# A change to a kernel

A Trainium2 kernel in raw Bass. Each change is traced through the code before it is run; then its result is given, and at the end why.

## The inputs

From the reference program:

~~~python
D_MODEL = 1024
BATCH = 1
SEQ = 128
DEPTH = 2
DEC_BATCH = 1
DEC_SEQ = 128
PAST_LEN = 128
GRID_W = 64
N_MIXERS = 2
N_ATTN_LAYERS = (DEPTH + N_MIXERS - 1) // N_MIXERS
N_CONV_LAYERS = DEPTH // N_MIXERS
N_HEADS = 8
HEAD_DIM = 64
V_DIM = 2 * HEAD_DIM
ROPE_THETA = 10000.0
Q_BLOCK = 128
CONV_WIDTH = 31
N_EXPERTS = 16
N_GROUPS = 4
EXPERTS_PER_GROUP = N_EXPERTS // N_GROUPS
TOP_K = 2
D_EXPERT = 512
EPS = 1e-6
kernel_name = 'hybrid_diffattn_conformer_moe_prefix_dit_step'
_drawn_inputs = setup_inputs
def setup_inputs(seed: int = 0) -> dict:
    key = jax.random.key(seed)
    ks = list(jax.random.split(key, 40))
    def nrm(i, shape, scale):
        return jax.random.normal(ks[i], shape, jnp.float32) * scale
    D = D_MODEL
    return {
        'x_prompt': nrm(0, (BATCH, SEQ, D), 1.0),
        'x_sample': nrm(1, (DEC_BATCH, DEC_SEQ, D), 1.0),
        'cache_k': nrm(2, (DEC_BATCH, N_ATTN_LAYERS, PAST_LEN, N_HEADS, 2 * HEAD_DIM), 1.0),
        'cache_v': nrm(3, (DEC_BATCH, N_ATTN_LAYERS, PAST_LEN, N_HEADS, V_DIM), 1.0),
        'c': nrm(4, (DEC_BATCH, D), 1.0),
        'c_ctx': nrm(5, (D,), 1.0),
        'norm1_g': 1.0 + nrm(6, (DEPTH, D), 0.02),
        'norm2_g': 1.0 + nrm(7, (DEPTH, D), 0.02),
        'ada_w': nrm(8, (DEPTH, D, 6 * D), 0.5 * D ** -0.5),
        'ada_b': nrm(9, (DEPTH, 6 * D), 0.01),
        'attn_w_qkv': nrm(10, (N_ATTN_LAYERS, D, 3 * D), D ** -0.5),
        'attn_w_o': nrm(11, (N_ATTN_LAYERS, D, D), D ** -0.5),
        'attn_lambda_q1': nrm(12, (N_ATTN_LAYERS, HEAD_DIM), 0.1),
        'attn_lambda_k1': nrm(13, (N_ATTN_LAYERS, HEAD_DIM), 0.1),
        'attn_lambda_q2': nrm(14, (N_ATTN_LAYERS, HEAD_DIM), 0.1),
        'attn_lambda_k2': nrm(15, (N_ATTN_LAYERS, HEAD_DIM), 0.1),
        'attn_subln_g': 1.0 + nrm(16, (N_ATTN_LAYERS, V_DIM), 0.02),
        'conv_w_pw1': nrm(17, (N_CONV_LAYERS, D, 2 * D), D ** -0.5),
        'conv_b_pw1': nrm(18, (N_CONV_LAYERS, 2 * D), 0.01),
        'conv_w_dw': nrm(19, (N_CONV_LAYERS, CONV_WIDTH, D), CONV_WIDTH ** -0.5),
        'conv_b_dw': nrm(20, (N_CONV_LAYERS, D), 0.01),
        'conv_ln_g': 1.0 + nrm(21, (N_CONV_LAYERS, D), 0.02),
        'conv_ln_b': nrm(22, (N_CONV_LAYERS, D), 0.01),
        'conv_w_pw2': nrm(23, (N_CONV_LAYERS, D, D), D ** -0.5),
        'conv_b_pw2': nrm(24, (N_CONV_LAYERS, D), 0.01),
        'router_w': nrm(25, (D, N_EXPERTS), D ** -0.5),
        'router_bias': nrm(26, (N_EXPERTS,), 0.01),
        'moe_w_gate': nrm(27, (DEPTH, N_EXPERTS, D, D_EXPERT), D ** -0.5),
        'moe_w_up': nrm(28, (DEPTH, N_EXPERTS, D, D_EXPERT), D ** -0.5),
        'moe_w_down': nrm(29, (DEPTH, N_EXPERTS, D_EXPERT, D), D_EXPERT ** -0.5),
        'final_norm_g': 1.0 + nrm(30, (D,), 0.02),
    }
def setup_inputs(seed=0):
    import zlib
    import numpy as np
    out = dict(_drawn_inputs(seed))
    spreads = {}
    factors = {'norm1_g': 2.8,
     'attn_lambda_q2': 8.396,
     'attn_subln_g': 3.379,
     'conv_b_pw1': 18.183,
     'conv_b_dw': 11.588,
     'conv_ln_g': 10.573,
     'conv_ln_b': 30.456,
     'conv_b_pw2': 8.0,
     'final_norm_g': 7.506,
     'cache_k': 8.0,
     'cache_v': 8.0}
    for name, (base, spread) in spreads.items():
        noise = np.random.default_rng([zlib.crc32(name.encode()), seed]).standard_normal(out[name].shape)
        drawn = base * np.exp(spread * noise) if base else spread * noise
        out[name] = jnp.asarray(drawn.astype(out[name].dtype))
    for name, factor in factors.items():
        out[name] = (out[name] * factor).astype(out[name].dtype)
    return out
~~~

## The kernel

This version passes the check below. Parts that the changes do not touch are left out, as marked.

~~~python
from contextlib import ExitStack
import numpy as np
import concourse.bass as bass
from concourse import mybir
F32 = mybir.dt.float32
F32R = mybir.dt.float32r
I32 = mybir.dt.int32
ALU = mybir.AluOpType
ACT = mybir.ActivationFunctionType
AX = mybir.AxisListType.X
P = 128
D = 1024
DC = D // P
T = 128
HT = T // 2
NH = 8
HD = 64
NE = 16
# ... lines 19 to 21 left out
KW = 31
PAD = KW // 2
# ... lines 24 to 28 left out
FAR = 4096.0
# ... lines 30 to 50 stand in the diff
R_ADA = [0, 12]
R_G1 = [24, 26]
R_G2 = [28, 30]
# ... lines 54 to 56 left out
V_BPW1, V_BDW, V_LNG, V_LNB, V_SUB, V_ALL = 0, 16, 24, 32, 40, 41
def constants():
# ... lines 59 to 69 left out
    cols = np.tile(np.arange(grid_w, dtype=np.float32), T // grid_w)
# ... lines 71 to 82 left out
    return 6 * e - 2 + (half if e == NE else 2 * kind + half)
# ... lines 84 to 90 stand in the diff
    return sum(b < n for b in SPLIT)
# ... lines 92 to 95 left out
def trunk_kernel(nc, a, y_prompt, y_sample, new_k, new_v):
    ctx = ExitStack()
    with ctx:
        base = 16512
        place = [base]
        def at(name, off, shape, dt=F32):
            return nc.alloc_sbuf_tensor_at(name, shape, dt, offset=off)
# ... lines 103 to 108 left out
        ring = sb("ring", [P, RING, 4, 512])
# ... lines 110 to 115 left out
        mod = at("mod", mod_at, [P, 6, D])
        hT_at = take(8192)
        hT = at("hT", hT_at, [P, DC, 2, T])
# ... lines 119 to 124 stand in the diff
        yl = at("yl", mod_at + 4096, [P, 2, 512], F32R)
# ... lines 126 to 142 left out
        probsT = at("probsT", split_at + 12288, [P, 2, 2, P])
# ... lines 144 to 146 left out
        u_pad = at("u_pad", split_at, [P, DC, 2, T + 2 * PAD])
        conv = at("conv", split_at + 10112, [P, DC, 2, T])
# ... lines 149 to 167 left out
        chan = sb("chan", [P, V_ALL])
        wdw = sb("wdw", [P, DC, KW])
        cond = sb("cond", [P, 2, DC])
        silu_c = sb("silu_c", [P, 2, DC])
# ... lines 172 to 184 left out
        bank = [ctx.enter_context(nc.psum_tensor(f"bank{i}", [P, 512], F32)) for i in range(8)]
        ACC, G, U, DN, X = bank[0:4], bank[4], bank[5], bank[6], bank[7]
        def sem(name):
            return ctx.enter_context(nc.semaphore(name))
        landed = [sem(f"landed{i}") for i in range(RING)]
        pe_used = sem("pe_used")
        hi_done, lo_done = sem("hi_done"), sem("lo_done")
        in_first, in_x, in_vec = sem("in_first"), sem("in_x"), sem("in_vec")
        in_cache_k, in_cache_v, in_wdw = sem("in_cache_k"), sem("in_cache_v"), sem("in_wdw")
        out_kv, out_y = sem("out_kv"), sem("out_y")
        act_chain, dve_chain = sem("act_chain"), sem("dve_chain")
# ... lines 196 to 201 stand in the diff
        hT_mm, hT_act, hT_dve = sem("hT_mm"), sem("hT_act"), sem("hT_dve")
        x_mix, x_add, x_moe = sem("x_mix"), sem("x_add"), sem("x_moe")
        qkv_c, qkv_l, roped = sem("qkv_c"), sem("qkv_l"), sem("roped")
        qk_mm, qkT_act, qkT_dve = sem("qk_mm"), sem("qkT_act"), sem("qkT_dve")
        scores_mm, max_done, exp_done = sem("scores_mm"), sem("max_done"), sem("exp_done")
        combined, pT_mm, pT_evac = sem("combined"), sem("pT_mm"), sem("pT_evac")
        pv_mm, o_evac, o_normed, oT_mm, oT_evac = (sem("pv_mm"), sem("o_evac"), sem("o_normed"),
                                                   sem("oT_mm"), sem("oT_evac"))
        sub_ms, sub_rms = sem("sub_ms"), sem("sub_rms")
        wdw_mm, wdw_ready, sig_done, u_done = sem("wdw_mm"), sem("wdw_ready"), sem("sig_done"), sem("u_done")
        pads_zero, conv_dve = sem("pads_zero"), sem("conv_dve")
        sum_mm, centred, squared, var_mm = sem("sum_mm"), sem("centred"), sem("squared"), sem("var_mm")
        var_ready, std_ready, scaled, conv_silu = (sem("var_ready"), sem("std_ready"), sem("scaled"),
                                                   sem("conv_silu"))
# ... lines 216 to 226 left out
        def wait_block(eng, n, i=None):
            v = 16 * (n // RING + 1)
            eng.wait_ge(landed[n % RING], v if i is None else i * 16 + v)
        def high(sc, n, i=None):
            k = split_index(n)
            wait_block(sc, n, i)
            if k >= HI:
                sc.wait_ge(pe_used, lin(i, RING, SPLIT[k - HI] + 1))
            sc.activation(w_hi[:, k % HI, :, :], ring[:, n % RING, :, :], ACT.Copy).then_inc(hi_done, 1)
        def low(ve, n, i=None):
            k = split_index(n)
            ve.wait_ge(hi_done, lin(i, SPLITS, k + 1))
            ve.tensor_tensor(w_lo[n % RING][:, :, :], ring[:, n % RING, :, :], w_hi[:, k % HI, :, :],
                             ALU.subtract).then_inc(lo_done, 1)
        def lin(i, per_i, const):
            return const if i is None else i * per_i + const
        def ada_block(layer, n):
            src = a["ada_w"][layer].rearrange("(p c) n -> p c n", c=DC)
            g, hf = n // 2, n % 2
            return src[:, 4 * hf:4 * hf + 4, g * 512:(g + 1) * 512]
        def qkv_block(n):
            src = a["attn_w_qkv"][0].rearrange("(p c) n -> p c n", c=DC)
            g, hf = n // 2, n % 2
            return src[:, 4 * hf:4 * hf + 4, g * 512:(g + 1) * 512]
        def wo_block(n):
            src = a["attn_w_o"][0].rearrange("(c p) n -> p c n", p=P)
            g, hf = n // 2, n % 2
            return src[:, 4 * hf:4 * hf + 4, g * 512:(g + 1) * 512]
        PW1_ORDER = [0, 2, 1, 3]
        def pw1_block(n):
            src = a["conv_w_pw1"][0].rearrange("(p c) n -> p c n", c=DC)
            g, hf = PW1_ORDER[n // 2], n % 2
            return src[:, 4 * hf:4 * hf + 4, g * 512:(g + 1) * 512]
        def pw2_block(n):
            src = a["conv_w_pw2"][0].rearrange("(c p) n -> p c n", p=P)
            g, hf = n // 2, n % 2
            return src[:, 4 * hf:4 * hf + 4, g * 512:(g + 1) * 512]
# ... lines 264 to 270 left out
        def mixed(dram, t, g):
            return dram[t * HT:(t + 1) * HT, :]
        xp, xl = a["x_prompt"][0], a["x_sample"][0]
        def evac_transposed(copy, ni, t, q):
            src = bank[2 * t + q][:, :]
            if ni % 2:
# ... lines 277 to 282 stand in the diff
                    else (qT, kT)[what][:, 4 * q:4 * q + 4, g, :])
# ... lines 284 to 308 left out
        def _(sp):
            def load(n, src, i=None):
                sp.dma_start(ring[:, n % RING, :, :], src).then_inc(landed[n % RING], 16)
            def free(n, i=None):
                if n >= 0:
                    sp.wait_ge(pe_used, lin(i, RING, n + 1))
            def moe_stream(layer):
                def expert_step(e0, i=None):
                    e = lin(i, 2, e0)
                    for what in ("G0", "G1", "D0", "D1", "U0", "U1"):
                        if (what[0] == "D" and e0 == 0) or (what[0] != "D" and e0 == NE):
                            continue
                        n = BASE_MOE[layer] + expert_place(e0, what)
                        free(n - RING, i)
                        load(n, expert_block(layer, e - 1 if what[0] == "D" else e, what))
                expert_step(0)
                expert_step(1)
                with sp.Fori(0, 6) as i:
                    expert_step(2, i)
                    expert_step(3, i)
                for e0 in range(14, NE + 1):
                    expert_step(e0)
            def overflow(layer):
                sp.wait_ge(routed, 3 * layer + 3)
                n_over = sp.value_load(flag[0:1, 0:1], min_val=0, max_val=1)
                with sp.If(n_over > 0):
                    o = over[layer]
                    for r in range(OVER):
                        with sp.Fori(0, NE) as e:
                            sp.wait_ge(o["dve"], e * OV_DVE + (r * NE * OV_DVE + 1))
                            for j, what in enumerate(("G0", "G1", "U0", "U1", "D0", "D1")):
# ... lines 340 to 370 stand in the diff
                sp.dma_start(mixed(y_sample[0], t, 1), h[HT:P, t, :]).then_inc(out_y, 16)
# ... lines 372 to 374 left out
        def _(pe):
            def row_bcast(out, r, stop):
                return pe.matmul(out, ident[0:R_ALL, r:r + 1].broadcast_to([R_ALL, P]), rows[:, :],
                                 start=True, stop=stop)
            def adaln(layer):
                pe.wait_ge(condT_ready, 4 * layer + 4)
                if layer:
# ... lines 382 to 390 stand in the diff
                                mm = pe.matmul(bank[n % 2][:, :], condT[:, 4 * hf + k, :, :], w[:, k, :],
                                               start=(hf == 0 and k == 0 and part == 0),
# ... lines 393 to 415 stand in the diff
                    for q in range(2):
# ... lines 417 to 423 left out
            def qkv_proj():
                for n in range(6):
                    if n >= 2:
# ... lines 427 to 433 stand in the diff
                                c = 4 * hf + k
                                mm = pe.matmul(bank[4 + 2 * (n % 2) + g][:, :], hT[:, c, g, :],
                                               ring[:, b % RING, k, :], start=(c == 0), stop=(c == DC - 1))
                        mm.then_inc(pe_used, 1)
# ... lines 438 to 467 left out
            def probs_transpose(un):
# ... lines 469 to 472 left out
                for kc in range(g + 1):
                    mm = pe.transpose(bank[un % 2][:, kc * P:(kc + 1) * P],
                                      probs[:, un % 2, kc * P:(kc + 1) * P], ident)
                mm.then_inc(pT_mm, 1)
# ... lines 477 to 488 stand in the diff
                qkv_proj()
                qk_transposes()
# ... lines 491 to 502 stand in the diff
                            hd = 4 * q + k
                            mm = pe.transpose(bank[2 * g + q][:, k * P:(k + 1) * P],
# ... lines 505 to 513 stand in the diff
                                c = 4 * hf + k
                                mm = pe.matmul(bank[4 + 2 * n + t][:, :], oT[:, c, t, :],
                                               ring[:, b % RING, k, :], start=(c == 0), stop=(c == DC - 1))
                        mm.then_inc(pe_used, 1)
            def convolution():
                pe.wait_ge(in_wdw, 16)
                for c in range(DC):
# ... lines 521 to 527 stand in the diff
                    wait_block(pe, b + 1)
                    if n == 3:
                        pe.wait_ge(wdw_ready, 1)
                    for k in range(4):
                        for c in range(DC):
                            mm = pe.matmul(bank[2 * n + k // 2][:, (k % 2) * 256:(k % 2) * 256 + 256],
                                           ring[:, (b + c // 4) % RING, c % 4, k * P:(k + 1) * P],
# ... lines 535 to 541 stand in the diff
                pe.wait_ge(squared, 1)
                for c in range(DC):
# ... lines 544 to 555 stand in the diff
                                c = 4 * hf + k
                                mm = pe.matmul(bank[4 + 2 * n + t][:, :], conv_act[:, c, t, :, :],
                                               ring[:, b % RING, k, :], start=False, stop=(c == DC - 1))
                        mm.then_inc(pe_used, 1)
# ... lines 560 to 573 left out
            def experts(layer):
                eo, b0 = NE * layer, BASE_MOE[layer]
# ... lines 576 to 667 left out
            def overflow(layer):
# ... lines 669 to 712 left out
            pe.transpose(X[:, 0:V_ALL], chan_rows[:, :], ident[0:V_ALL, 0:V_ALL]).then_inc(chan_mm, 1)
# ... lines 714 to 721 stand in the diff
                else:
# ... lines 723 to 734 left out
        def _(sc):
# ... lines 736 to 741 left out
            def evac_hT(ni):
                for q in range(2):
                    sc.wait_ge(hT_mm, 4 * ni + q + 1)
                    evac_transposed(lambda o, i_: sc.activation(o, i_, ACT.Copy), ni, 0, q).then_inc(hT_act, 1)
            def adaln(layer):
# ... lines 747 to 777 stand in the diff
                    sc.wait_ge(qk_mm, m + 1)
                    if QK_ITEMS[m][:2] == (0, 0):
                        sc.wait_ge(roped, 1)
                    sc.activation(qk_target(m), bank[m % 4][:, :], ACT.Copy).then_inc(qkT_act, 1)
                for un in range(2 * NH + 2):
                    if un < 2 * NH:
# ... lines 784 to 790 left out
                        for m in range(2):
                            sc.activation(probs[:, un % 2, m * 256:m * 256 + w],
                                          bank[4 + 2 * (un % 2) + m][:, 0:w], ACT.Exp,
                                          bias=stat[:, 8 + 2 * (un % 2) + m:9 + 2 * (un % 2) + m],
# ... lines 795 to 800 stand in the diff
# ... lines 801 to 803 left out
                        sc.activation(probsT[:, v % 2, 0:v % 2 + 1, :], bank[v % 2][:, 0:w],
                                      ACT.Copy).then_inc(pT_evac, 1)
# ... lines 806 to 812 stand in the diff
                for m in range(4):
                    g, q = m // 2, m % 2
                    sc.wait_ge(oT_mm, m + 1)
                    sc.activation(oT[:, 4 * q:4 * q + 4, :, g * HT:(g + 1) * HT],
                                  bank[m][:, :].rearrange("p (c t i) -> p c t i", c=4, t=2),
                                  ACT.Copy, scale=chan[:, V_SUB:V_SUB + 1]).then_inc(oT_evac, 1)
# ... lines 819 to 830 stand in the diff
                sc.activation(rstd_c[:, :], mean[:, :], ACT.Sqrt).then_inc(std_ready, 1)
                sc.wait_ge(scaled, 1)
                for c in range(DC):
                    sc.activation(conv_act[:, c, :, :, :].rearrange("p t g i -> p g t i"),
                                  conv[:, c, :, :].rearrange("p g (t i) -> p g t i", t=2),
                                  ACT.Silu, bias=chan[:, V_LNB + c:V_LNB + c + 1],
                                  scale=chan[:, V_LNG + c:V_LNG + c + 1]).then_inc(conv_silu, 1)
            def experts(layer):
                eo, b0 = NE * layer, BASE_MOE[layer]
                def high_tokens(e0, i=None):
                    par = e0 % 2
                    sc.wait_ge(gathered, lin(i, 2, eo + e0 + 1))
                    if eo + e0 >= 2:
                        sc.wait_ge(pe_used, lin(i, RING, b0 + (expert_place(e0 - 2, "U1") + 1 if e0 >= 2 else 0)))
# ... lines 845 to 909 left out
            def overflow(layer):
                o = over[layer]
                n_over = sc.value_load(flag[0:1, 0:1], min_val=0, max_val=1)
                with sc.If(n_over > 0):
                    for r in range(OVER):
                        with sc.Fori(0, NE) as e:
                            sc.wait_ge(o["pe"], e * OV_PE + (r * NE * OV_PE + 2))
                            sc.activation(over_g[0:SLOTS, 0, :], G[0:SLOTS, :], ACT.Silu).then_inc(o["act"], 1)
            for dst, src in SMALL:
                sc.dma_start(dst, src).then_inc(in_vec, 16)
            for t in range(2):
                sc.dma_start(x[0:HT, t, :], mixed(xp, t, 0)).then_inc(in_x, 16)
                sc.dma_start(x[HT:P, t, :], mixed(xl, t, 1)).then_inc(in_x, 16)
            sc.dma_start(cache_v_sb[:, :], a["cache_v"][0, 0].rearrange("t h e -> t (h e)")).then_inc(in_cache_v, 16)
            sc.wait_ge(in_first, IN_FIRST)
            sc.activation(silu_c[:, :, :], cond[:, :, :], ACT.Silu).then_inc(cond_silu, 1)
            sc.wait_ge(lam_sums, 2)
            sc.activation(lam[:, 2:4], lam[:, 0:2], ACT.Exp).then_inc(lam_exp, 1)
# ... lines 928 to 937 stand in the diff
# ... lines 938 to 950 left out
# ... lines 951 to 974 stand in the diff
        def _(ve):
            chain = [0]
            def link(ins):
                chain[0] += 1
                ins.then_inc(dve_chain, 1)
                ve.wait_ge(dve_chain, chain[0])
            def adaln(layer):
# ... lines 982 to 985 left out
                for g in range(2):
                    c32 = silu_c[:, g, :].unsqueeze(2).broadcast_to([P, DC, 32])
                    ve.tensor_copy(condT[:, :, 2 * g, :], c32).then_inc(condT_ready, 1)
                    ve.wait_ge(condT_ready, 4 * layer + 2 * g + 1)
# ... lines 990 to 1012 stand in the diff
                ve.wait_ge(rms_ready, ni + 1)
                link(ve.reciprocal(stat[:, 6:8], stat[:, 4:6]))
# ... lines 1015 to 1021 stand in the diff
                    ve.tensor_tensor(h[:, t, :], h[:, t, :], mod[:, 3 * w, :], ALU.add).then_inc(h_ready, 1)
# ... lines 1023 to 1025 left out
            def add_gated(layer, gate):
                for n in range(2):
                    ve.wait_ge(pe_used, BASE_MOE[layer] - 2 + 2 * n)
                    for t in range(2):
                        cols = slice(n * 512, (n + 1) * 512)
                        link(ve.tensor_tensor(h[:, t, cols], bank[4 + 2 * n + t][:, :], mod[:, gate, cols], ALU.mult))
                        ve.tensor_tensor(x[:, t, cols], x[:, t, cols], h[:, t, cols], ALU.add).then_inc(x_mix, 1)
# ... lines 1033 to 1039 stand in the diff
                x1, x2 = qk[:, :, :, 0, :], qk[:, :, :, 1, :]
                cos, sin = (cst[:, c0:c0 + 32].rearrange("p (a f) -> p a f", a=2).unsqueeze(1)
                            .broadcast_to([P, 32, 2, 16]) for c0 in (C_COS, C_SIN))
# ... lines 1043 to 1048 left out
                ve.tensor_tensor(x2, x2, s1, ALU.add).then_inc(roped, 1)
# ... lines 1050 to 1055 left out
                for un in range(2 * NH + 1):
                    if un < 2 * NH:
# ... lines 1058 to 1060 left out
                        for m in range(2):
                            ins = ve.reduce_max(stat[:, 48 + 2 * b + m:49 + 2 * b + m],
# ... lines 1063 to 1080 left out
                ve.wait_ge(o_evac, 2 * NH)
                link(ve.tensor_tensor(o_sq[:, :, :], h[:, :, :], h[:, :, :], ALU.mult))
                link(ve.reduce_sum(stat[:, 16:32], o_sq[:, :, :].rearrange("p g (n e) -> p (g n) e", n=NH), AX))
                ve.tensor_scalar(stat[:, 16:32], stat[:, 16:32], 1.0 / P, EPS, ALU.mult, ALU.add).then_inc(sub_ms, 1)
                ve.wait_ge(sub_rms, 1)
                link(ve.reciprocal(stat[:, 56:72], stat[:, 32:48]))
# ... lines 1087 to 1092 stand in the diff
                  .then_inc(wdw_ready, 1)
                ve.wait_ge(pads_zero, 2)
                for cc in range(DC):
                    q, k = cc // 4, cc % 4
                    ve.wait_ge(sig_done, cc + 1)
                    ve.scalar_tensor_tensor(out=u_pad[:, cc, :, PAD:PAD + T],
                                            in0=bank[4 * q + k // 2][:, (k % 2) * 256:(k % 2) * 256 + 256]
                                            .rearrange("p (g i) -> p g i", g=2),
# ... lines 1101 to 1108 stand in the diff
                ve.tensor_tensor(all_c, all_c, mean[:, :].unsqueeze(1).broadcast_to([P, DC, 2 * T]),
# ... lines 1110 to 1112 left out
                ve.tensor_scalar(mean[:, :], bank[1][:, 0:256], 1.0 / D, EPS, ALU.mult, ALU.add)\
                  .then_inc(var_ready, 1)
                ve.wait_ge(std_ready, 1)
# ... lines 1116 to 1121 stand in the diff
                link(ve.tensor_tensor(scratch, v, top.unsqueeze(2).broadcast_to(shape), ALU.is_equal))
                link(ve.tensor_tensor(scratch, scratch, prio.unsqueeze(1).broadcast_to(shape), ALU.mult))
                link(ve.tensor_reduce(top, scratch, AX, ALU.max))
                link(ve.tensor_tensor(out, scratch, top.unsqueeze(2).broadcast_to(shape), ALU.is_equal))
# ... lines 1126 to 1164 left out
            def experts(layer):
                eo, b0 = NE * layer, BASE_MOE[layer]
# ... lines 1167 to 1239 left out
                for t in range(2):
                    for hf in range(2):
                        cols = slice(hf * 512, (hf + 1) * 512)
# ... lines 1243 to 1247 left out
            def overflow(layer):
                o = over[layer]
                n_over = ve.value_load(flag[0:1, 0:1], min_val=0, max_val=1)
                with ve.If(n_over > 0):
                    ve.memset(over_g[SLOTS:P, 1, :], 0.0).then_inc(o["dve"], 1)
                    for r in range(OVER):
                        with ve.Fori(0, NE) as e:
                            done = [0]
# ... lines 1256 to 1352 left out
~~~

## The check

Each version is built for the chip and then run in the instruction-level simulator with its race detector on. The run must end, and the outputs must be finite and agree with the reference within bounds. A version can fail by a data race, a semaphore race, a deadlock, NaN or inf, wrong values, a read of memory that it has not written, or a refusal by the build. The simulator fills memory that was never written with NaN and refuses most reads of bytes that still belong to an earlier tile. The race detector takes semaphore waits and drains, with what follows from them, as order. Queue order serves between TensorE's matmuls and transposes, except in the row-tile case below; on another engine it does not order a compute instruction's write after an earlier compute instruction's read, whatever the distance. It also counts as data races, when nothing orders them, two engines on one PSUM bank and 32-partition quadrant, reads included; two matmuls from different row tiles of one tiling mode into one bank and quadrant; and two Pool instructions in which different Q7 cores both read or both write the same 16 partitions, the cores being counted from each operand's start partition. A wait on an engine's compute instruction covers its earlier compute instructions. Most reads of SBUF or PSUM bytes last written under another tensor's name are refused, padding included.

## Change 1, to the kernel above

~~~diff
--- before.py
+++ after.py
@@ -30,21 +30,25 @@
 BIG = 1e30
 RING = 12
 HI = 5
-ADA_BLOCKS = 24
+ADA_BLOCKS = 12
 QKV_BLOCKS = 12
 WO_BLOCKS = 4
 PW1_BLOCKS = 8
 PW2_BLOCKS = 4
 MOE_BLOCKS = 96
-MIX0_BLOCKS = ADA_BLOCKS + QKV_BLOCKS + WO_BLOCKS
-MIX1_BLOCKS = ADA_BLOCKS + PW1_BLOCKS + PW2_BLOCKS
-BASE_MIX = [0, MIX0_BLOCKS + MOE_BLOCKS]
-BASE_MOE = [MIX0_BLOCKS, MIX0_BLOCKS + MOE_BLOCKS + MIX1_BLOCKS]
+MIX0_BLOCKS = ADA_BLOCKS + QKV_BLOCKS + ADA_BLOCKS + WO_BLOCKS
+MIX1_BLOCKS = ADA_BLOCKS + PW1_BLOCKS + ADA_BLOCKS + PW2_BLOCKS
+BASE_ADA1 = [0, MIX0_BLOCKS + MOE_BLOCKS]
+BASE_PROJ = [BASE_ADA1[k] + ADA_BLOCKS for k in range(2)]
+BASE_ADA2 = [BASE_PROJ[0] + QKV_BLOCKS, BASE_PROJ[1] + PW1_BLOCKS]
+BASE_OUT = [BASE_ADA2[k] + ADA_BLOCKS for k in range(2)]
+BASE_MOE = [BASE_OUT[0] + WO_BLOCKS, BASE_OUT[1] + PW2_BLOCKS]
+ADA2_BANKS = [(3,), (2, 3)]
+ADA2_STEP = 3
 C_ID, C_ONE, C_TRI, C_SLOT, C_COS, C_SIN, C_PR4, C_PR16 = 0, 128, 256, 384, 512, 544, 576, 580
 C_OVER = 596
 C_FOLD = C_OVER + 64
 C_ALL = C_FOLD + P
-CONV_DVE = DC
 OV_DVE, OV_PE = 18, 5
 QK_ITEMS = [(2, 0, 0), (2, 0, 1), (1, 0, 0), (1, 0, 1), (0, 0, 0), (0, 0, 1),
             (0, 1, 0), (0, 1, 1), (1, 1, 0), (1, 1, 1)]
@@ -84,7 +88,7 @@
 NATIVE = "U1"
 NOT_SPLIT = {BASE_MOE[k] + expert_place(e, NATIVE) for k in range(2) for e in range(NE)}
 for k in range(2):
-    NOT_SPLIT |= set(range(BASE_MIX[k] + ADA_BLOCKS, BASE_MOE[k]))
+    NOT_SPLIT |= set(range(BASE_PROJ[k], BASE_MOE[k]))
 SPLIT = [n for n in range(BASE_MOE[1] + MOE_BLOCKS) if n not in NOT_SPLIT]
 SPLITS = 10
 def split_index(n):
@@ -119,6 +123,7 @@
         hTm = at("hTm", hT_at, [P, DC, 2, P])
         moe_tmp = at("moe_tmp", hT_at, [P, 4, 512])
         condT = at("condT", hT_at, [P, DC, 4, 32], F32R)
+        condM = at("condM", hT_at, [P, DC, 2, HT])
         ada_part = at("ada_part", hT_at + 4096, [P, 2, 512])
         xs = at("xs", hT_at, [P, 2, DC, P], F32R)
         yh = at("yh", mod_at, [P, 2, 512], F32R)
@@ -196,6 +201,8 @@
         cond_silu, condT_ready = sem("cond_silu"), sem("condT_ready")
         ada_mm, part_evac, ada_evac = sem("ada_mm"), sem("part_evac"), sem("ada_evac")
         ada_gmm, ada_gcopy = sem("ada_gmm"), sem("ada_gcopy")
+        ada2_evac, scale2_done = sem("ada2_evac"), sem("scale2_done")
+        condM_ready = sem("condM_ready")
         chan_mm, chan_ready = sem("chan_mm"), sem("chan_ready")
         lam_sums, lam_exp = sem("lam_sums"), sem("lam_exp")
         ssq, ms_ready, rms_ready, h_ready = sem("ssq"), sem("ms_ready"), sem("rms_ready"), sem("h_ready")
@@ -277,6 +284,8 @@
                 return copy(hTm[:, 4 * q:4 * q + 4, t, :], src.rearrange("p (c i) -> p c i", c=4))
             return copy(hT[:, 4 * q:4 * q + 4, :, t * HT:(t + 1) * HT],
                         src.rearrange("p (c g i) -> p c g i", c=4, g=2))
+        def ada2_bank(layer, n):
+            return bank[ADA2_BANKS[layer][n % len(ADA2_BANKS[layer])]]
         def qk_target(m):
             what, g, q = QK_ITEMS[m]
             return (ckT[:, 4 * q:4 * q + 4, :] if what == 2
@@ -340,31 +349,22 @@
                                 sp.dma_start(over_w[:, j, :, :], expert_block(layer, e, what)).then_inc(o["w"], 16)
             for dst, src in FIRST:
                 sp.dma_start(dst, src).then_inc(in_first, 16)
-            for n in range(ADA_BLOCKS):
-                free(n - RING)
-                load(n, ada_block(0, n))
-            for n in range(QKV_BLOCKS):
-                free(ADA_BLOCKS + n - RING)
-                load(ADA_BLOCKS + n, qkv_block(n))
-            for n in range(WO_BLOCKS):
-                free(ADA_BLOCKS + QKV_BLOCKS + n - RING)
-                load(ADA_BLOCKS + QKV_BLOCKS + n, wo_block(n))
-            moe_stream(0)
-            overflow(0)
-            b = BASE_MIX[1]
-            for n in range(ADA_BLOCKS):
-                free(b + n - RING)
-                load(b + n, ada_block(1, n))
-            b += ADA_BLOCKS
-            for n in range(PW1_BLOCKS):
-                free(b + n - RING)
-                load(b + n, pw1_block(n))
-            b += PW1_BLOCKS
-            for n in range(PW2_BLOCKS):
-                free(b + n - RING)
-                load(b + n, pw2_block(n))
-            moe_stream(1)
-            overflow(1)
+            for layer, proj, n_proj, out, n_out in ((0, qkv_block, QKV_BLOCKS, wo_block, WO_BLOCKS),
+                                                    (1, pw1_block, PW1_BLOCKS, pw2_block, PW2_BLOCKS)):
+                for n in range(ADA_BLOCKS):
+                    free(BASE_ADA1[layer] + n - RING)
+                    load(BASE_ADA1[layer] + n, ada_block(layer, n))
+                for n in range(n_proj):
+                    free(BASE_PROJ[layer] + n - RING)
+                    load(BASE_PROJ[layer] + n, proj(n))
+                for n in range(ADA_BLOCKS):
+                    free(BASE_ADA2[layer] + n - RING)
+                    load(BASE_ADA2[layer] + n, ada_block(layer, ADA_BLOCKS + n))
+                for n in range(n_out):
+                    free(BASE_OUT[layer] + n - RING)
+                    load(BASE_OUT[layer] + n, out(n))
+                moe_stream(layer)
+                overflow(layer)
             sp.wait_ge(h_ready, 10)
             for t in range(2):
                 sp.dma_start(mixed(y_prompt[0], t, 0), h[0:HT, t, :]).then_inc(out_y, 16)
@@ -382,9 +382,9 @@
                     pe.wait_ge(x_moe, layer)
                 def products(n):
                     if n >= 2:
-                        pe.wait_ge(part_evac, 12 * layer + n - 1)
+                        pe.wait_ge(part_evac, 6 * layer + n - 1)
                     for hf in range(2):
-                        b = BASE_MIX[layer] + 2 * n + hf
+                        b = BASE_ADA1[layer] + 2 * n + hf
                         pe.wait_ge(lo_done, split_index(b) + 1)
                         for k in range(4):
                             for part, w in enumerate((w_hi[:, split_index(b) % HI], w_lo[b % RING][:, :, :])):
@@ -393,23 +393,39 @@
                                                stop=(hf == 1 and k == 3 and part == 1))
                         mm.then_inc(pe_used, 1)
                 def fold(n):
-                    pe.wait_ge(part_evac, 12 * layer + n + 1)
+                    pe.wait_ge(part_evac, 6 * layer + n + 1)
                     if n >= 4:
-                        pe.wait_ge(ada_evac, 12 * layer + n - 3)
+                        pe.wait_ge(ada_evac, 6 * layer + n - 3)
                     row_bcast(bank[2 + n % 4][:, :], R_ADA[layer] + n, False)
                     pe.matmul(bank[2 + n % 4][:, :], cst[:, C_FOLD:C_FOLD + P], ada_part[:, n % 2, :],
                               start=False, stop=True).then_inc(ada_mm, 1)
-                    i, j = n // 6, n % 6
-                    if j in (2, 3):
-                        if i or layer:
-                            pe.wait_ge(ada_evac, 12 * layer + 6 * i + j - 6 + 1)
-                        row_bcast(bank[4 + j][:, :], (R_G2 if i else R_G1)[layer] + j - 2, True)\
-                            .then_inc(ada_gmm, 1)
-                for n in range(13):
-                    if n < 12:
+                    if n in (2, 3):
+                        row_bcast(bank[4 + n][:, :], R_G1[layer] + n - 2, True).then_inc(ada_gmm, 1)
+                for n in range(7):
+                    if n < 6:
                         products(n)
                     if n:
                         fold(n - 1)
+            def ada2_chunk(layer, c):
+                n, k = c // DC, c % DC
+                b = BASE_ADA2[layer] + c // 4
+                out = ada2_bank(layer, n)[:, :]
+                if k == 0:
+                    if n == 0:
+                        pe.wait_ge(condM_ready, layer + 1)
+                    if n >= len(ADA2_BANKS[layer]):
+                        pe.wait_ge(ada2_evac, 6 * layer + n - len(ADA2_BANKS[layer]) + 1)
+                    row_bcast(out, R_ADA[layer] + 6 + n, False)
+                if k % 4 == 0:
+                    wait_block(pe, b)
+                mm = pe.matmul(out, condM[:, k, :, :], ring[:, b % RING, k % 4, :],
+                               start=False, stop=(k == DC - 1))
+                if k % 4 == 3:
+                    mm.then_inc(pe_used, 1)
+            def ada2_weights(layer):
+                pe.wait_ge(ada2_evac, 6 * layer + 6)
+                for q in range(2):
+                    row_bcast(bank[2 + q][:, :], R_G2[layer] + q, True).then_inc(ada_gmm, 1)
             def transpose_h(ni):
                 for t in range(2):
                     pe.wait_ge(h_ready, 2 * ni + t + 1)
@@ -427,7 +443,7 @@
                         pe.wait_ge(qkv_c, n - 1)
                         pe.wait_ge(qkv_l, n - 1)
                     for hf in range(2):
-                        b = ADA_BLOCKS + 2 * n + hf
+                        b = BASE_PROJ[0] + 2 * n + hf
                         wait_block(pe, b)
                         for k in range(4):
                             for g in range(2):
@@ -477,12 +493,12 @@
             def pv(un):
                 hd, g = un // 2, un % 2
                 pe.wait_ge(pT_evac, un + 1)
-                if un >= 2:
-                    pe.wait_ge(o_evac, un - 1)
+                if un:
+                    pe.wait_ge(o_evac, un)
                 for kc in range(g + 1):
                     val = (cache_v_sb[:, hd * P:(hd + 1) * P] if kc < g
                            else qkv[:, g, 2 * D + hd * P:2 * D + (hd + 1) * P])
-                    mm = pe.matmul(bank[2 + un % 2][:, 0:P], probsT[:, un % 2, kc, :], val,
+                    mm = pe.matmul(bank[2][:, 0:P], probsT[:, un % 2, kc, :], val,
                                    start=(kc == 0), stop=(kc == g))
                 mm.then_inc(pv_mm, 1)
             def attention():
@@ -491,12 +507,15 @@
                 for un in range(2 * NH + 2):
                     if un < 2 * NH:
                         scores(un)
+                        for c in range(ADA2_STEP * un, ADA2_STEP * (un + 1)):
+                            ada2_chunk(0, c)
                     if 1 <= un <= 2 * NH:
                         probs_transpose(un - 1)
                     if un >= 2:
                         pv(un - 2)
                 pe.wait_ge(o_normed, 1)
                 pe.wait_ge(pT_evac, 2 * NH)
+                pe.wait_ge(ada2_evac, 6)
                 for g in range(2):
                     for q in range(2):
                         for k in range(4):
@@ -505,9 +524,10 @@
                                               h[:, g, hd * P:(hd + 1) * P], ident)
                         mm.then_inc(oT_mm, 1)
                 pe.wait_ge(oT_evac, 4)
+                ada2_weights(0)
                 for n in range(2):
                     for hf in range(2):
-                        b = ADA_BLOCKS + QKV_BLOCKS + 2 * n + hf
+                        b = BASE_OUT[0] + 2 * n + hf
                         wait_block(pe, b)
                         for k in range(4):
                             for t in range(2):
@@ -521,7 +541,7 @@
                     mm = pe.transpose(X[:, c * KW:(c + 1) * KW], wdw_rows[:, c * P:(c + 1) * P],
                                       ident[0:KW, 0:KW])
                 mm.then_inc(wdw_mm, 1)
-                b0 = BASE_MIX[1] + ADA_BLOCKS
+                b0 = BASE_PROJ[1]
                 for n in range(4):
                     b = b0 + 2 * n
                     wait_block(pe, b)
@@ -535,7 +555,10 @@
                                            hT[:, c, :, :], start=(c == 0), stop=(c == DC - 1))
                             if k == 3 and c % 4 == 3:
                                 mm.then_inc(pe_used, 1)
-                pe.wait_ge(conv_dve, CONV_DVE * KW)
+                pe.wait_ge(sig_done, 4)
+                for c in range(6 * DC):
+                    ada2_chunk(1, c)
+                pe.wait_ge(conv_dve, DC * KW)
                 for c in range(DC):
                     mm = pe.matmul(bank[0][:, 0:256], ones, conv[:, c, :, :], start=(c == 0), stop=(c == DC - 1))
                 mm.then_inc(sum_mm, 1)
@@ -544,12 +567,13 @@
                     mm = pe.matmul(bank[1][:, 0:256], ones, conv_sq[:, c, :, :], start=(c == 0),
                                    stop=(c == DC - 1))
                 mm.then_inc(var_mm, 1)
+                ada2_weights(1)
                 pe.wait_ge(conv_silu, DC)
                 for n in range(2):
                     for t in range(2):
                         row_bcast(bank[4 + 2 * n + t][:, :], R_PW2 + n, False)
                     for hf in range(2):
-                        b = b0 + PW1_BLOCKS + 2 * n + hf
+                        b = BASE_OUT[1] + 2 * n + hf
                         wait_block(pe, b)
                         for k in range(4):
                             for t in range(2):
@@ -714,8 +738,8 @@
             pe.wait_ge(chan_ready, 2)
             for layer in range(2):
                 adaln(layer)
-                pe.wait_ge(ada_evac, 12 * layer + 12)
-                pe.wait_ge(ada_gcopy, 4 * layer + 4)
+                pe.wait_ge(ada_evac, 6 * layer + 6)
+                pe.wait_ge(ada_gcopy, 2 * layer + 2)
                 transpose_h(2 * layer)
                 if layer == 0:
                     attention()
@@ -747,31 +771,38 @@
                 if layer:
                     sc.wait_ge(x_moe, layer)
                 def part(n):
-                    sc.wait_ge(pe_used, BASE_MIX[layer] + 2 * n + 2)
+                    sc.wait_ge(pe_used, BASE_ADA1[layer] + 2 * n + 2)
                     if n >= 2:
-                        sc.wait_ge(ada_mm, 12 * layer + n - 1)
+                        sc.wait_ge(ada_mm, 6 * layer + n - 1)
                     sc.activation(ada_part[:, n % 2, :], bank[n % 2][:, :], ACT.Copy).then_inc(part_evac, 1)
                 def weights(n):
-                    i, j = n // 6, n % 6
-                    if j in (2, 3):
-                        q = j - 2
-                        sc.wait_ge(ada_gmm, 4 * layer + 2 * i + q + 1)
-                        sc.activation(mod[:, 3 * i + 1, q * 512:(q + 1) * 512], bank[6 + q][:, :],
+                    if n in (2, 3):
+                        sc.wait_ge(ada_gmm, 4 * layer + n - 1)
+                        sc.activation(mod[:, 1, (n - 2) * 512:(n - 1) * 512], bank[4 + n][:, :],
                                       ACT.Copy).then_inc(ada_gcopy, 1)
-                for n in range(14):
-                    if n < 12:
-                        high(sc, BASE_MIX[layer] + 2 * n)
-                        high(sc, BASE_MIX[layer] + 2 * n + 1)
-                    if 1 <= n < 13:
+                for n in range(8):
+                    if n < 6:
+                        high(sc, BASE_ADA1[layer] + 2 * n)
+                        high(sc, BASE_ADA1[layer] + 2 * n + 1)
+                    if 1 <= n < 7:
                         part(n - 1)
                     if n >= 2:
                         weights(n - 2)
+            def ada2_cond(layer):
+                sc.wait_ge(pe_used, BASE_ADA2[layer])
+                sc.activation(condM[:, :, :, :], silu_c[:, :, :].rearrange("p g c -> p c g").unsqueeze(3)
+                              .broadcast_to([P, DC, 2, HT]), ACT.Copy).then_inc(condM_ready, 1)
+            def ada2_copy(layer, n):
+                sc.wait_ge(pe_used, BASE_ADA2[layer] + 2 * n + 2)
+                sc.activation(mod[:, 3 + n // 2, (n % 2) * 512:(n % 2) * 512 + 512],
+                              ada2_bank(layer, n)[:, :], ACT.Copy).then_inc(ada2_evac, 1)
             def attention():
                 for n in range(6):
-                    sc.wait_ge(pe_used, ADA_BLOCKS + 2 * n + 2)
+                    sc.wait_ge(pe_used, BASE_PROJ[0] + 2 * n + 2)
                     sc.activation(qkv[:, 0, n * 512:(n + 1) * 512], bank[4 + 2 * (n % 2)][:, :],
                                   ACT.Copy).then_inc(qkv_c, 1)
                 sc.wait_ge(qkv_c, 6)
+                ada2_cond(0)
                 sc.dma_start(new_k, qkv[:, 0, D:2 * D]).then_inc(out_kv, 16)
                 sc.dma_start(new_v, qkv[:, 0, 2 * D:3 * D]).then_inc(out_kv, 16)
                 for m in range(0, len(QK_ITEMS), 2):
@@ -795,6 +826,9 @@
                                           scale=HD ** -0.5,
                                           accum_out=stat[:, 12 + 2 * (un % 2) + m:13 + 2 * (un % 2) + m])\
                               .then_inc(exp_done, 1)
+                    for n in range(6):
+                        if (DC * n + DC - 1) // ADA2_STEP == un - 1:
+                            ada2_copy(0, n)
                     if 1 <= un <= 2 * NH:
                         v = un - 1
                         w = (v % 2 + 1) * P
@@ -806,7 +840,7 @@
                     if un >= 2:
                         v = un - 2
                         sc.wait_ge(pv_mm, v + 1)
-                        sc.activation(h[:, v % 2, (v // 2) * P:(v // 2 + 1) * P], bank[2 + v % 2][:, 0:P],
+                        sc.activation(h[:, v % 2, (v // 2) * P:(v // 2 + 1) * P], bank[2][:, 0:P],
                                       ACT.Copy).then_inc(o_evac, 1)
                 sc.wait_ge(sub_ms, 1)
                 sc.activation(stat[:, 32:48], stat[:, 16:32], ACT.Sqrt).then_inc(sub_rms, 1)
@@ -819,12 +853,15 @@
             def convolution():
                 for cc in range(DC):
                     q, k = cc // 4, cc % 4
-                    sc.wait_ge(pe_used, BASE_MIX[1] + ADA_BLOCKS + 4 * q + 4)
+                    sc.wait_ge(pe_used, BASE_PROJ[1] + 4 * q + 4)
                     if cc >= 2:
                         sc.wait_ge(u_done, cc - 1)
                     sc.activation(sig[:, cc % 2, :], bank[4 * q + 2 + k // 2][:, (k % 2) * 256:(k % 2) * 256 + 256],
                                   ACT.Sigmoid, bias=chan[:, V_BPW1 + DC + cc:V_BPW1 + DC + cc + 1])\
                       .then_inc(sig_done, 1)
+                ada2_cond(1)
+                for n in range(6):
+                    ada2_copy(1, n)
                 sc.wait_ge(centred, 1)
                 sc.activation(conv_sq[:, :, :, :], conv[:, :, :, :], ACT.Square).then_inc(squared, 1)
                 sc.wait_ge(var_ready, 1)
@@ -928,10 +965,10 @@
             for layer in range(2):
                 adaln(layer)
                 if layer:
-                    sc.wait_ge(pe_used, BASE_MIX[1] + ADA_BLOCKS)
+                    sc.wait_ge(pe_used, BASE_PROJ[1])
                     sc.dma_start(wdw_rows[:, :], a["conv_w_dw"][0]).then_inc(in_wdw, 16)
                 else:
-                    sc.wait_ge(pe_used, ADA_BLOCKS)
+                    sc.wait_ge(pe_used, BASE_PROJ[0])
                     sc.dma_start(cache_k_sb[:, :], a["cache_k"][0, 0].rearrange("t h e -> t (h e)"))\
                       .then_inc(in_cache_k, 16)
                     sc.wait_ge(in_x, 64)
@@ -951,24 +988,9 @@
                 overflow(layer)
             sc.wait_ge(x_moe, 2)
             square_sums(4)
-        def depthwise(eng, chunks, done):
-            n = len(chunks)
-            for k in range(KW):
-                for ci, c in enumerate(chunks):
-                    if k:
-                        eng.wait_ge(done, (k - 1) * n + ci + 1)
-                    shifted = u_pad[:, c, :, k:k + T]
-                    if k == 0:
-                        ins = eng.tensor_scalar(conv[:, c, :, :], shifted, wdw[:, c, 0:1],
-                                                chan[:, V_BDW + c:V_BDW + c + 1], ALU.mult, ALU.add)
-                    else:
-                        ins = eng.scalar_tensor_tensor(out=conv[:, c, :, :], in0=shifted,
-                                                       scalar=wdw[:, c, k:k + 1], in1=conv[:, c, :, :],
-                                                       op0=ALU.mult, op1=ALU.add)
-                    ins.then_inc(done, 1)
         @block.gpsimd
         def _(pool):
-            pool.wait_ge(pe_used, BASE_MIX[1] + ADA_BLOCKS)
+            pool.wait_ge(pe_used, BASE_PROJ[1])
             for lo in (0, PAD + T):
                 pool.memset(u_pad[:, :, :, lo:lo + PAD], 0.0).then_inc(pads_zero, 1)
         @block.vector
@@ -990,23 +1012,29 @@
                     ve.tensor_tensor(condT[:, :, 2 * g + 1, :], c32, condT[:, :, 2 * g, :],
                                      ALU.subtract).then_inc(condT_ready, 1)
                 def finish(n):
-                    i, j = n // 6, n % 6
-                    ve.wait_ge(ada_mm, 12 * layer + n + 1)
-                    dst = mod[:, 3 * i + j // 2, (j % 2) * 512:(j % 2) * 512 + 512]
+                    ve.wait_ge(ada_mm, 6 * layer + n + 1)
+                    dst = mod[:, n // 2, (n % 2) * 512:(n % 2) * 512 + 512]
                     src = bank[2 + n % 4][:, :]
-                    if j in (2, 3):
-                        ve.wait_ge(ada_gcopy, 4 * layer + 2 * i + j - 1)
+                    if n in (2, 3):
+                        ve.wait_ge(ada_gcopy, 2 * layer + n - 1)
                         ins = ve.scalar_tensor_tensor(out=dst, in0=src, scalar=1.0, in1=dst,
                                                       op0=ALU.add, op1=ALU.mult)
                     else:
                         ins = ve.tensor_copy(dst, src)
                     ins.then_inc(ada_evac, 1)
-                for n in range(14):
-                    if n < 12:
-                        low(ve, BASE_MIX[layer] + 2 * n)
-                        low(ve, BASE_MIX[layer] + 2 * n + 1)
+                for n in range(8):
+                    if n < 6:
+                        low(ve, BASE_ADA1[layer] + 2 * n)
+                        low(ve, BASE_ADA1[layer] + 2 * n + 1)
                     if n >= 2:
                         finish(n - 2)
+            def ada2_scale(layer):
+                ve.wait_ge(ada_gmm, 4 * layer + 4)
+                for q in range(2):
+                    cols = slice(q * 512, (q + 1) * 512)
+                    ve.scalar_tensor_tensor(out=mod[:, 4, cols], in0=mod[:, 4, cols], scalar=1.0,
+                                            in1=bank[2 + q][:, :], op0=ALU.add, op1=ALU.mult)\
+                      .then_inc(scale2_done, 1)
             def rms(ni):
                 ve.wait_ge(ssq, 2 * ni + 2)
                 ve.tensor_scalar(stat[:, 2:4], stat[:, 0:2], 1.0 / D, EPS, ALU.mult, ALU.add).then_inc(ms_ready, 1)
@@ -1015,7 +1043,10 @@
             def norm_mod(ni):
                 layer, w = ni // 2, ni % 2
                 rms(ni)
-                ve.wait_ge(ada_evac, 12 * layer + 6 * w + 4)
+                if w:
+                    ve.wait_ge(scale2_done, 2 * layer + 2)
+                else:
+                    ve.wait_ge(ada_evac, 6 * layer + 4)
                 for t in range(2):
                     link(ve.scalar_tensor_tensor(out=h[:, t, :], in0=x[:, t, :], scalar=stat[:, 6 + t:7 + t],
                                                  in1=mod[:, 3 * w + 1, :], op0=ALU.mult, op1=ALU.mult))
@@ -1033,7 +1064,7 @@
                 ve.wait_ge(x_mix, 4 * layer + 4)
             def attention():
                 for n in range(6):
-                    ve.wait_ge(pe_used, ADA_BLOCKS + 2 * n + 2)
+                    ve.wait_ge(pe_used, BASE_PROJ[0] + 2 * n + 2)
                     ve.tensor_copy(qkv[:, 1, n * 512:(n + 1) * 512], bank[5 + 2 * (n % 2)][:, :]).then_inc(qkv_l, 1)
                 ve.wait_ge(qkv_l, 6)
                 qk = qkv[:, 1, 0:2 * D].rearrange("p (n a two f) -> p n a two f", n=32, a=2, two=2)
@@ -1087,6 +1118,22 @@
                 o = h[:, :, :].rearrange("p g (n e) -> p (g n) e", n=NH)
                 ve.tensor_tensor(o, o, stat[:, 56:72].unsqueeze(2).broadcast_to([P, 16, P]), ALU.mult)\
                   .then_inc(o_normed, 1)
+                ada2_scale(0)
+            def depthwise(q):
+                for k in range(KW):
+                    for ci in range(4):
+                        c = 4 * q + ci
+                        if k:
+                            ve.wait_ge(conv_dve, 4 * (KW * q + k - 1) + ci + 1)
+                        shifted = u_pad[:, c, :, k:k + T]
+                        if k == 0:
+                            ins = ve.tensor_scalar(conv[:, c, :, :], shifted, wdw[:, c, 0:1],
+                                                   chan[:, V_BDW + c:V_BDW + c + 1], ALU.mult, ALU.add)
+                        else:
+                            ins = ve.scalar_tensor_tensor(out=conv[:, c, :, :], in0=shifted,
+                                                          scalar=wdw[:, c, k:k + 1], in1=conv[:, c, :, :],
+                                                          op0=ALU.mult, op1=ALU.add)
+                        ins.then_inc(conv_dve, 1)
             def convolution():
                 ve.wait_ge(wdw_mm, 1)
                 ve.tensor_copy(wdw[:, :, :], X[:, 0:DC * KW].rearrange("p (c k) -> p c k", c=DC))\
@@ -1101,8 +1148,9 @@
                                             scalar=chan[:, V_BPW1 + cc:V_BPW1 + cc + 1],
                                             in1=sig[:, cc % 2, :].rearrange("p (g i) -> p g i", g=2),
                                             op0=ALU.add, op1=ALU.mult).then_inc(u_done, 1)
-                ve.wait_ge(u_done, DC)
-                depthwise(ve, range(CONV_DVE), conv_dve)
+                    if k == 3:
+                        ve.wait_ge(u_done, 4 * q + 4)
+                        depthwise(q)
                 ve.wait_ge(sum_mm, 1)
                 link(ve.tensor_scalar(mean[:, :], bank[0][:, 0:256], 1.0 / D, None, ALU.mult))
                 all_c = conv[:, :, :, :].rearrange("p c g i -> p c (g i)")
@@ -1116,6 +1164,7 @@
                 link(ve.reciprocal(rstd_c[:, :], rstd_c[:, :]))
                 ve.tensor_tensor(all_c, all_c, rstd_c[:, :].unsqueeze(1).broadcast_to([P, DC, 2 * T]),
                                  ALU.mult).then_inc(scaled, 1)
+                ada2_scale(1)
             def first_max(out, v, n, prio, scratch, top):
                 shape = [P, 2, n]
                 link(ve.tensor_reduce(top, v, AX, ALU.max))
~~~

### Trace

1. Hunks in order.
 - Constants: `ADA_BLOCKS` 24→12, new `BASE_*` tables, `ADA2_BANKS = [(3,), (2, 3)]`, `ADA2_STEP = 3`. `NOT_SPLIT` now runs from `BASE_PROJ` to `BASE_MOE`.
 - SBUF: `condM` at `hT_at`. Semaphores `ada2_evac`, `scale2_done`, `condM_ready`. Helper `ada2_bank`.
 - SP: one loop loads ada1, projection, ada2, out.
 - PE: `adaln` has 6 groups. `ada2_chunk` and `ada2_weights` are new. `pv` uses bank 2 only. Chunks are placed in the attention loop and after the pw1 projection.
 - ACT: `adaln` is shortened; `ada2_cond`, `ada2_copy`, copies in the attention loop and in `convolution`.
 - Pool: the memset wait is renamed.
 - DVE: `finish` is shortened; `ada2_scale`; `norm_mod` waits on `scale2_done`; depthwise is split by q.

2. Block numbers. `BASE_ADA1[0]` = 0, `BASE_PROJ[0]` = 12, `BASE_ADA2[0]` = 24, `BASE_OUT[0]` = 36, `BASE_MOE[0]` = 40, the old 24+12+4. Layer 1: ada1 at 136, projection at 148, ada2 at 156, out at 168, MoE at 172 (old: 40+96+36 = 172). The SP order matches these bases, and each load waits `pe_used` of n-12+1. The sequence agrees.

3. First-half adaln. PE, ACT and DVE run n up to 6, 7 and 7, so `part_evac`, `ada_mm` and `ada_evac` each rise by 6 per layer. The waits use 6*layer. `ada_gmm` gains 2 here and 2 in `ada2_weights`: ACT waits 4*layer+n-1 = 1, 2 then 5, 6, and `ada2_scale` waits 4*layer+4. `ada_gcopy` rises by 2 per layer, matching `2 * layer + 2`. These counts close.

4. `condM` is 8*2*64*4 = 4096 bytes over the front of `hT` (8192). Could it overwrite `hT` while PE reads it? `ada2_cond` waits `pe_used` ≥ `BASE_ADA2`, which is every projection block, so the projection reads are over. `ada_part`, at `hT_at + 4096`, is not touched. PE waits `condM_ready` at layer+1. Closed. The operand is [128, 2, 64] against a [128, 512] fp32 block into one bank; the shapes are legal.

5. Bank 3 at the start of attention. `QK_ITEMS` m=7 used bank 3 and is evacuated by DVE. Does chunk 0 overwrite it first? `condM_ready` precedes the ACT evacuations and says nothing of them. `scores(0)` comes before chunk 0, but its waits are in left-out lines. This remains undecided.

6. Chunk schedule on PE, layer 0. At each `un` < 16, after `scores(un)`, chunks 3un to 3un+2 run. un=0: 0,1,2 (n=0). un=1: 3,4,5. un=2: 6,7,8. Chunk 7 has k=7, closes n=0 and increments `pe_used` to 24+2 = 26. Chunk 8 has n=1, k=0. The code is `if n >= len(ADA2_BANKS[layer])`, 1 ≥ 1, so `pe.wait_ge(ada2_evac, 6*0 + 1 - 1 + 1)`, which is `ada2_evac` ≥ 1. PE stops at that wait inside un=2, before `probs_transpose(1)` and `pv(0)`.

7. Who raises `ada2_evac`? Only `ada2_copy` on ACT. In the ACT loop copy n is issued when `(DC * n + DC - 1) // ADA2_STEP == un - 1`. For n=0: 7//3 = 2, hence un = 3. n=1: 15//3 = 5, un = 6. n=2: 23//3 = 7, un = 8. n=5: 47//3 = 15, un = 16. So the first increment is issued in ACT's iteration un=3.

8. Can ACT reach un=3 while PE sits at chunk 8? ACT's un=2 iteration does the exps of un=2, which PE's `scores(2)` can feed. No copy qualifies, since un-1 = 1. It then evacuates `probsT` for v=1. At its end the printed lines are `if un >= 2: v = un - 2; sc.wait_ge(pv_mm, v + 1)`, so `pv_mm` ≥ 1. `pv_mm` is incremented only by `pv`, and the first call is `pv(un - 2)` at PE un=2, placed after the chunk loop of that same iteration. At PE un=0 and 1 no `pv` runs. So `pv_mm` is 0 while PE waits at chunk 8.

9. The cycle. PE waits `ada2_evac` ≥ 1, which is issued by ACT un=3. ACT un=2 waits `pv_mm` ≥ 1, which is issued by PE after chunk 8. Is there another path for either? The adaln copies raise `ada_evac` and `ada_gcopy`, which are different semaphores, and DVE raises only `scale2_done` for the second half. Each engine's queue stops at its wait, and the PE instruction stream is in program order. Neither wait can be met. It does not depend on timing or data.

10. Would the same happen elsewhere? n=1 ends at chunk 15, the first of un=5, and chunk 16 in un=5 waits evac 2, issued at ACT un=6: the same shape. n=2 ends at chunk 23, the last of un=7, and chunk 24 in un=8 waits evac 3, which ACT issues in un=8 after exps fed by `scores(8)`; PE issues those scores before chunk 24, so that boundary would pass. The single bank 3 is what makes the early boundary fatal.

11. Layer 1, briefly. Chunks use banks 2 and 3 in turn, and ACT runs the six copies in a row without waiting on later PE work. `sig_done` ≥ 4 covers the ACT reads of banks 2 and 3 (cc 0 to 3). The u_pad products for cc 0 to 3 read banks 0 and 1. `ada2_weights(1)` waits `ada2_evac` ≥ 12. The DVE depthwise waits: q=0 k=1 ci=0 waits 1, and q=1 k=1 ci=0 waits 4*31+1 = 125, the matching instruction. The total is 8*31 = 248, as PE waits.

12. `pv` in bank 2 alone waits `o_evac` ≥ un, so reuse is ordered. `ada2_scale(0)` reads banks 2 and 3 after `ada_gmm` ≥ 4, and PE writes them after `oT_evac` 4. Both hold.

13. Weighing. The bank 3 question of step 5 rests on unseen waits and is only possible. The cycle of step 9 is in printed lines and certain on every schedule. The forecast is that the run stops in layer 0's attention, with PE at chunk 8 and ACT at `pv_mm`.

Verdict before the run: it deadlocks (chance of passing: 3 in 100).

### Result

The version deadlocked.

~~~text
DeadlockException: Deadlock detected!
simulate(): machine quiescent with 56 timeline(s) still parked — deadlock:
  core 0 I-1149: parked on SemWait { wait: SyncWait { sync_type: semaphore, id: 132, ant_name: Some("ada2_evac"), wait_mode: sem_ge_imm, wait_value: Some(1), wait_reg: None }, receive_overhead_ns: 29 }
  core 0 I-206: parked on SemWait { wait: SyncWait { sync_type: semaphore, id: 112, ant_name: Some("pe_used"), wait_mode: sem_ge_imm, wait_value: Some(27), wait_reg: None }, receive_overhead_ns: 0 }
  core 0 I-4256: parked on SemWait { wait: SyncWait { sync_type: semaphore, id: 159, ant_name: Some("pT_mm"), wait_mode: sem_ge_imm, wait_value: Some(2), wait_reg: None }, receive_overhead_ns: 8 }
[cut]
~~~

## Trying a fix

Step 9 found this cycle: I-1149 is PE's `ada2_evac` ≥ 1. ACT stops earlier than `pv_mm`: `pT_mm` ≥ 2 needs `probs_transpose(1)`, also behind chunk 8. Each copy must precede ACT's `pT_mm` wait in its closing iteration; changing its condition mends n=0, 1, 3 and 4 together.

~~~diff
--- before.py
+++ after.py
@@ -828,5 +828,5 @@
                               .then_inc(exp_done, 1)
                     for n in range(6):
-                        if (DC * n + DC - 1) // ADA2_STEP == un - 1:
+                        if (DC * n + DC - 1) // ADA2_STEP == un:
                             ada2_copy(0, n)
                     if 1 <= un <= 2 * NH:
~~~

The copies now fall in ACT iterations 2, 5, 7, 10, 13 and 15. Each waits for a closing chunk that PE issues after the same iteration's `scores`, and precedes ACT's wait on the `pT_mm` count that PE raises in that same iteration and its waits on `pv_mm`. PE can then pass the next chunk's `ada2_evac` wait. All six copies still occur once. The remaining risk is a hidden fault: bank 3 at chunk 0 against DVE's evacuation of item 7, or an unseen overlap with `condM` or `mod`. Chance of passing: 72 in 100.

The patched version passed the check.

The run confirms that this one-line change cures the cycle; the patched version was not run on a chip. "Each copy must precede" is too wide: chunk 24 starts only in `un` = 8, so n = 2 would pass with the old condition, though the failing run never got that far, and n = 5 has no next chunk. ACT's `pT_mm` wait rests on left-out lines. Given up is the iteration of slack between a closing chunk and its copy.

## Why change 1 failed

The deciding rule is the code's: each engine has its own in-order instruction stream and its waits block it. The Trainium skill's overview describes separate streams joined only by semaphores, and its hang guide names unsatisfiable waits as a cause. Before the change the attention loop held no adaLN work, so PE had no wait there for an adaLN copy that ACT issues an iteration later. A chip would hang too; not run.

The trace in hindsight. The verdict before the run was right. Steps 6 and 7 hold, and with step 8's count of `pv_mm` they decided it.

False: step 8, "It then evacuates `probsT` for v=1". That evacuation needs a `pT_mm` count that PE raises only after chunk 8, so ACT stops there. Step 13, "ACT at `pv_mm`", is false for the same reason, and so is step 9 where it takes that as the wait ACT stands at. The `pT_mm` wait itself stood in left-out lines. The `pv_mm` wait later in the same iteration could not be met either, so the printed lines alone still prove the deadlock.

Step 5 rested on left-out lines. The patched version keeps chunk 0 right after `scores(0)` in bank 3 and shows no race in the simulator, which answers that doubt for the checker. Step 10's same shape at chunk 16 was never reached in the failing run. In the patched version that boundary still falls inside `un` = 5, but ACT now issues the copy of n = 1 in its own `un` = 5, and the run passes it.

To carry over. When work sharing one PSUM bank is interleaved into another engine's loop, check, at each group boundary, that the evacuation is issued in a consumer iteration reachable without anything the producer issues after its wait. A boundary falling mid-iteration is the first one to run by hand.
